# A change to a kernel

A Trainium2 kernel in Tile. Each change is traced through the code before it is run; then its result is given, and at the end why.

## The inputs

From the reference program:

~~~python
D_MODEL = 1024
BATCH = 1
SEQ = 1024
DEPTH = 2
N_EVEN = (DEPTH + 1) // 2
N_ODD = DEPTH // 2
ALPHA = (2 * DEPTH) ** 0.25
BETA = (8 * DEPTH) ** -0.25
LN_EPS = 1e-5
SC_WIDTH = D_MODEL
SC_KERNEL = 3
SSM_INNER = D_MODEL
SSM_HEADDIM = 64
SSM_HEADS = SSM_INNER // SSM_HEADDIM
SSM_GROUPS = 2
SSM_STATE = 128
SSM_CONV = 4
SSM_CHUNK = 128
SSM_XBC = SSM_INNER + 2 * SSM_GROUPS * SSM_STATE
MIX0_IN = 3 * SC_WIDTH + SSM_INNER + SSM_XBC + SSM_HEADS
MIX0_OUT = SC_WIDTH + SSM_INNER
FOX_HEADS = 16
FOX_HEADDIM = D_MODEL // FOX_HEADS
FOX_WIDTH = FOX_HEADS * FOX_HEADDIM
FOX_IN = 3 * FOX_WIDTH + FOX_HEADS
FOX_BLOCK = 128
D_FF = 2816
FFN_KERNEL = 3
kernel_name = 'hybrid_sconv_ssd_fox_deepnorm'
~~~

The reference program's inputs, by name, type and shape:

~~~text
x: float32 [1, 1024, 1024]
sc_ssm_w_in: float32 [1, 1024, 5648]
sc_conv_w: float32 [1, 3, 1024]
ssm_conv_w: float32 [1, 4, 1536]
ssm_conv_b: float32 [1, 1536]
ssm_dt_bias: float32 [1, 16]
ssm_a_log: float32 [1, 16]
ssm_d: float32 [1, 16]
ssm_norm_g: float32 [1, 1024]
sc_ssm_w_out: float32 [1, 2048, 1024]
fox_w_in: float32 [1, 1024, 3088]
fox_b_f: float32 [1, 16]
fox_w_out: float32 [1, 1024, 1024]
ffn_w_up: float32 [2, 1024, 5632]
ffn_conv_w: float32 [2, 3, 5632]
ffn_conv_b: float32 [2, 5632]
ffn_w_down: float32 [2, 2816, 1024]
ln_mix_g: float32 [2, 1024]
ln_mix_b: float32 [2, 1024]
ln_ffn_g: float32 [2, 1024]
ln_ffn_b: float32 [2, 1024]
~~~

## The kernel

This version passes the check below.

~~~python
import math
from contextlib import ExitStack
import concourse.bass as bass
import concourse.tile as tile
from concourse import mybir
from concourse._compat import with_exitstack
from concourse.masks import make_identity
F32 = mybir.dt.float32
F32R = mybir.dt.float32r
AF = mybir.ActivationFunctionType
ALU = mybir.AluOpType
PSUM = bass.MemoryType.PSUM
DRAM = bass.MemoryType.DRAM
P = 128
L = 1024
D = 1024
NT = L // P
KD = D // P
NH = 16
DFF = 2816
NFF = DFF // P
ALPHA = 4.0 ** 0.25
EPS = 1e-5
MASKED = 1e38
LAG = 1
VLAG = 2
FILL = 36
LEAD = -4
NPROJ = 4
class Net:
    def __init__(self, ctx, tc, io):
        self.ctx, self.tc, self.nc, self.io = ctx, tc, tc.nc, io
        pool = lambda name, **k: ctx.enter_context(tc.tile_pool(name=name, **k))
        self.const = pool("const", bufs=1)
        self.xp = pool("xT", bufs=1)
        self.wp = pool("w", bufs=1)
        self.ps = pool("ps", bufs=1, space=PSUM)
        self.mm_next = 0
        self.low_engine = self.nc.vector
        self.dr = pool("dr", bufs=1, space=DRAM)
        self.small = pool("small", bufs=4)
        self.consts()
    def mm_ps(self, among=(0, 1, 2)):
        n = among[self.mm_next % len(among)]
        self.mm_next += len(among) > 1
        return self.ps.tile([P, L], F32, tag=f"mm{n}", name="mm")
    def sm_ps(self):
        return self.ps.tile([P, 512], F32, tag="sm", name="sm", bufs=2)
    def consts(self):
        nc, c, io = self.nc, self.const, self.io
        self.ident = c.tile([P, P], F32, name="ident")
        make_identity(nc, self.ident)
        self.tri = c.tile([P, P], F32, name="tri")
        nc.gpsimd.memset(self.tri, 1.0)
        nc.gpsimd.affine_select(out=self.tri, in_=self.tri, compare_op=ALU.is_ge, fill=0.0,
                                base=0, pattern=[[1, P]], channel_multiplier=-1)
        self.ones = c.tile([P, P], F32, name="ones")
        nc.gpsimd.memset(self.ones, 1.0)
        self.nhalf = c.tile([P, 16], F32, name="nhalf")
        nc.gpsimd.memset(self.nhalf, -0.5)
    def params(self):
        nc, c, io = self.nc, self.const, self.io
        def load(name, shape, src):
            t = c.tile(shape, F32, name=name)
            nc.sync.dma_start(t, src)
            return t
        self.ffn_cw = load("ffn_cw", [P, 2, 44, 3], io["ffn_conv_w"])
        self.ffn_cb = load("ffn_cb", [P, 2, 44], io["ffn_conv_b"])
        self.sc_cw = load("sc_cw", [P, 8, 3], io["sc_conv_w"])
        self.ssm_cw = load("ssm_cw", [P, 12, 4], io["ssm_conv_w"])
        self.ssm_cb = load("ssm_cb", [P, 12], io["ssm_conv_b"])
        self.norm_g = load("norm_g", [P, 8], io["ssm_norm_g"])
        row = lambda a: a.broadcast_to([P, a.shape[-1]])
        self.dt_bias = load("dt_bias", [P, NH], row(io["ssm_dt_bias"]))
        self.a_log = load("a_log", [P, NH], row(io["ssm_a_log"]))
        self.d_skip = load("d_skip", [P, NH], row(io["ssm_d"]))
        self.b_f = load("b_f", [P, NH], row(io["fox_b_f"]))
    def split(self, high, low, src, engine=None):
        self.nc.scalar.copy(high, src)
        (engine or self.nc.vector).tensor_sub(low, src, high.bitcast(F32))
    def raw(self, src):
        t = self.wp.tile([P, D], F32, tag="wraw", name="wraw", bufs=2)
        self.nc.sync.dma_start(t, src)
        return t
    def weight(self, src, into=None):
        h, l = into or [self.wp.tile([P, D], F32R, tag=t, name=t, bufs=2) for t in ("wh", "wl")]
        self.split(h, l, self.raw(src), self.low_engine)
        return h, l
    def pair(self, pool, tag, bufs):
        return [pool.tile([P, D], F32R, tag=tag + x, name=tag + x, bufs=bufs) for x in "hl"]
    def new_xT(self):
        self.xh = self.xp.tile([P, KD, L], F32R, tag="xh", name="xh")
        self.xl = self.xp.tile([P, KD, L], F32R, tag="xl", name="xl")
        self.fresh = 3
    def project_steps(self, srcs, among=(0, 1, 2), each=48):
        nc = self.nc
        ws = [src if isinstance(src, (tuple, list)) else self.weight(src) for src in srcs]
        ps = [self.mm_ps(among) for _ in srcs]
        steps = [(k, t, n, half) for k in range(KD) for t in range(len(srcs)) for n in range(3) for half in range(2)]
        if len(srcs) == 1 and (self.fresh > 0 or len(among) == 1):
            self.fresh -= 1
            steps.sort(key=lambda s: s[3])
        for i, (k, t, n, half) in enumerate(steps):
            h, l = ws[t]
            w, x = ((h, self.xh), (h, self.xl), (l, self.xh))[n]
            hs = slice(half * 512, half * 512 + 512)
            nc.tensor.matmul(ps[t][:, hs], lhsT=w[:, k * P:(k + 1) * P], rhs=x[:, k, hs],
                             start=(k == 0 and n == 0), stop=(k == KD - 1 and n == 2))
            if i % each == each - 1:
                yield
        return ps
    def project(self, *srcs):
        steps = self.project_steps(srcs)
        while True:
            try:
                next(steps)
            except StopIteration as stop:
                return stop.value if len(srcs) > 1 else stop.value[0]
    def conv(self, out, ps, w, bias=None):
        nc = self.nc
        K = w.shape[-1]
        if bias is None:
            nc.scalar.activation(out, ps, AF.Copy, scale=w[:, K - 1:K])
        else:
            nc.scalar.activation(out, ps, AF.Identity, scale=w[:, K - 1:K], bias=bias)
        for s in range(1, K):
            nc.vector.scalar_tensor_tensor(out=out[:, s:], in0=ps[:, :L - s], scalar=w[:, K - 1 - s:K - s],
                                           in1=out[:, s:], op0=ALU.mult, op1=ALU.add)
    def down(self, ys, ws, evac, late=0):
        nc = self.nc
        n = len(ys)
        blocks = [range(3)] + [[i] for i in range(3, NT)] if late else [[i] for i in range(NT)]
        for block in blocks:
            ps = {i: self.mm_ps() for i in block}
            for js in (range(n - late), range(n - late, n)):
                for i in block:
                    for j in js:
                        (yh, yl), (wh, wl) = ys[j], ws[j]
                        for m, (y, w) in enumerate(((yh, wh), (yh, wl), (yl, wh))):
                            for hs in (slice(0, 512), slice(512, D)):
                                nc.tensor.matmul(ps[i][:, hs], lhsT=y[:, i * P:(i + 1) * P], rhs=w[:, hs],
                                                 start=(j == 0 and m == 0), stop=(j == n - 1 and m == 2))
            for i in block:
                evac(i, ps[i])
    def log1p_exp_neg_abs(self, x, tmp):
        nc, V = self.nc, self.nc.vector
        e, d, z, p = tmp
        nc.scalar.activation(e, x, AF.Abs)
        nc.scalar.activation(e, e, AF.Exp, scale=-1.0)
        V.tensor_scalar_add(d, e, 2.0)
        V.reciprocal(d, d)
        V.tensor_mul(d, d, e)
        V.tensor_mul(z, d, d)
        V.tensor_scalar_mul(p, z, 1.0 / 17)
        for c in (15, 13, 11, 9, 7, 5, 3):
            V.scalar_tensor_tensor(out=p, in0=p, scalar=1.0 / c, in1=z, op0=ALU.add, op1=ALU.mult)
        V.scalar_tensor_tensor(out=p, in0=p, scalar=1.0, in1=d, op0=ALU.add, op1=ALU.mult)
        return p
    def inv_sqrt(self, out, var, n):
        v = self.small.tile([P, n], F32, tag="isq", name="isq")
        self.nc.vector.tensor_scalar_add(v, var, EPS)
        self.nc.gpsimd.tensor_tensor(out, v, self.nhalf[:, :n], op=ALU.pow)
    def thin_weight(self, src, into):
        nc = self.nc
        raw = self.wp.tile([P, KD, P], F32, tag="wraw", name="wraw", bufs=2)
        nc.gpsimd.memset(raw, 0.0)
        nc.sync.dma_start(raw[:, :, :NH], src)
        self.split(*into, raw.rearrange("p k c -> p (k c)"))
        return into
    def token_major_16(self, ps, t):
        nc = self.nc
        nc.scalar.copy(t[:NH], ps[:NH])
        tp = self.sm_ps()
        for i in range(NT):
            nc.tensor.transpose(tp[:, i * NH:(i + 1) * NH], t[:NH, i * P:(i + 1) * P], self.ident[:NH, :NH])
        return tp
    def ln_params(self, pool, g, b, tag=None):
        t = [pool.tile([P, D], F32, name=n, **(dict(tag=tag, bufs=2) if tag else {})) for n in ("lng", "lnb")]
        for x, src in zip(t, (g, b)):
            self.nc.sync.dma_start(x, src.broadcast_to([P, D]))
        return t
    def layer_norm(self, r, ps, rsum, lg, lb):
        nc, V = self.nc, self.nc.vector
        t = lambda name: self.small.tile([P, 1], F32, tag=name, name=name)
        nm, sq, rs = t("nm"), t("sq"), t("rs")
        V.tensor_scalar_mul(nm, rsum, -1.0 / D)
        nc.scalar.activation(ps, r, AF.Square, bias=nm, accum_out=sq)
        V.scalar_tensor_tensor(out=r, in0=r, scalar=nm, in1=lg, op0=ALU.add, op1=ALU.mult)
        V.tensor_scalar(sq, sq, 1.0 / D, EPS, op0=ALU.mult, op1=ALU.add)
        nc.gpsimd.tensor_tensor(rs, sq, self.nhalf[:, :1], op=ALU.pow)
        V.scalar_tensor_tensor(out=r, in0=r, scalar=rs, in1=lb, op0=ALU.mult, op1=ALU.add)
    def to_xT(self, i, r):
        nc = self.nc
        ts = slice(i * P, (i + 1) * P)
        for q in range(2):
            ps = self.sm_ps()
            for k in range(4):
                nc.tensor.transpose(ps[:, k * P:(k + 1) * P], r[:, (4 * q + k) * P:(4 * q + k + 1) * P], self.ident)
            ks = slice(4 * q, 4 * q + 4)
            self.split(self.xh[:, ks, ts], self.xl[:, ks, ts], ps.rearrange("p (k t) -> p k t", k=4))
    def ffn(self, layer, r, last):
        nc, tc, io = self.nc, self.tc, self.io
        xh, xl = self.xh, self.xl
        with tc.tile_pool(name=f"ffn{layer}", bufs=1) as fp:
            lg, lb = self.ln_params(fp, io["ln_ffn_g"][layer], io["ln_ffn_b"][layer])
            rsum = self.small.tile([P, NT], F32, tag="rsum", name="rsum", bufs=1)
            def up(j):
                t = []
                for c in (j, NFF + j):
                    ps = self.project(io["ffn_w_up"][layer, c])
                    a = fp.tile([P, L], F32, tag="ug", name="ug", bufs=4)
                    self.conv(a, ps, self.ffn_cw[:, layer, c], self.ffn_cb[:, layer, c:c + 1])
                    t.append(a)
                u, g = t
                nc.scalar.activation(g, g, AF.Silu)
                nc.vector.tensor_mul(u, u, g)
                h, l = self.pair(fp, "y", 4)
                self.split(h, l, u)
                return h, l
            ys = []
            groups = [range(g, g + 2) for g in range(0, NFF - 4, 2)] + [range(NFF - 4, NFF)]
            for group in groups:
                first, final = group[0] == 0, group[-1] == NFF - 1
                while len(ys) < min(group[-1] + 2, NFF):
                    ys.append(up(len(ys)))
                ws = []
                for n, j in enumerate(group):
                    into = self.pair(fp, "w", 3) if n < 3 else \
                        [fp.tile([P, D], F32R, tag="ug", name="w" + x, bufs=4) for x in "hl"]
                    ws.append(self.weight(io["ffn_w_down"][layer, j], into))
                if final and not last:
                    self.new_xT()
                def evac(i, ps):
                    nc.vector.scalar_tensor_tensor(out=r[i], in0=r[i], scalar=ALPHA if first else 1.0, in1=ps,
                                                   op0=ALU.mult, op1=ALU.add,
                                                   **({"accum_out": rsum[:, i:i + 1]} if final else {}))
                    if final:
                        self.layer_norm(r[i], ps, rsum[:, i:i + 1], lg, lb)
                        if last:
                            nc.sync.dma_start(io["out"][i * P:(i + 1) * P, :], r[i])
                        else:
                            self.to_xT(i, r[i])
                self.down([ys[j] for j in group], ws, evac, late=1 if final else 0)
    def mixer0(self):
        nc, tc, io = self.nc, self.tc, self.io
        V = nc.vector
        win = io["sc_ssm_w_in"]
        self.new_xT()
        self.fresh = 0
        first = []
        for k in range(KD):
            if k < 2:
                first.append(self.weight(win[32 + k]))
            raw = self.rp.tile([P, L], F32, tag=f"r{k}", name="xraw")
            nc.sync.dma_start(raw, io["xT"][k])
            self.split(self.xh[:, k, :], self.xl[:, k, :], raw)
        ya_d = self.dr.tile([8, P, L], F32, name="ya_d")
        acs_d = self.dr.tile([P, P], F32, name="acs_d")
        u_d = self.dr.tile([8, P, L], F32, name="u_d")
        with ExitStack() as s1:
            cq = s1.enter_context(tc.tile_pool(name="cq", bufs=1))
            xs = [self.rp.tile([P, D], F32, tag=f"r{c}", name=f"xs{c}") for c in range(NT)]
            with ExitStack() as s2:
                sp = s2.enter_context(tc.tile_pool(name="ssd", bufs=1))
                thin = self.thin_weight(io["sc_ssm_w_dt"], [cq.tile([P, D], F32R, tag="q", name="w16", bufs=2) for _ in "hl"])
                third = self.weight(win[34], [sp.tile([P, D], F32R, tag="R", name="w34", bufs=3) for _ in "hl"])
                started = self.project(*first)
                self.params()
                sm = lambda name: sp.tile([P, P], F32, name=name)
                chead = lambda a: a.rearrange("p (c h) -> p c h", h=NH)
                over_c = lambda a: a.unsqueeze(1).broadcast_to([P, NT, NH])
                dps = self.token_major_16(self.project(thin), cq.tile([P, L], F32, tag="cv", name="t16", bufs=2))
                dtr, dt, dta = sm("dtr"), sm("dt"), sm("dta")
                V.tensor_add(chead(dtr), chead(dps[:, :P]), over_c(self.dt_bias))
                lp = self.log1p_exp_neg_abs(dtr, [sm(n) for n in ("e", "d", "z", "p")])
                V.tensor_scalar_max(dtr, dtr, 0.0)
                V.scalar_tensor_tensor(out=dt, in0=lp, scalar=2.0, in1=dtr, op0=ALU.mult, op1=ALU.add)
                ea = self.small.tile([P, NH], F32, tag="ea", name="ea", bufs=1)
                nc.scalar.activation(ea, self.a_log, AF.Exp)
                V.scalar_tensor_tensor(out=chead(dta), in0=chead(dt), scalar=-1.0, in1=over_c(ea),
                                       op0=ALU.mult, op1=ALU.mult)
                aps = self.sm_ps()
                nc.tensor.matmul(aps[:, :P], lhsT=self.tri, rhs=dta, start=True, stop=True)
                acs, eacs, cd, dtd = sm("acs"), sm("eacs"), sm("cd"), sm("dtd")
                V.tensor_copy(acs, aps[:, :P])
                nc.scalar.activation(eacs, aps[:, :P], AF.Exp)
                tps = self.sm_ps()
                nc.tensor.matmul(tps[:, :P], lhsT=self.ones, rhs=dta, start=True, stop=True)
                nc.scalar.activation(cd, tps[:, :P], AF.Exp)
                V.tensor_sub(dtd, tps[:, :P], acs)
                nc.scalar.activation(dtd, dtd, AF.Exp)
                V.tensor_mul(dtd, dtd, dt)
                rps = self.sm_ps()
                nc.tensor.transpose(rps[:, :P], acs, self.ident)
                acsT = sm("acsT")
                V.tensor_copy(acsT, rps[:, :P])
                nc.sync.dma_start(acs_d, acsT)
                bch, cch, btok = [], [], []
                for j in range(12):
                    ps = started[j] if j < 2 else self.project(third if j == 2 else win[32 + j])
                    if j < 8:
                        a = cq.tile([P, L], F32, tag="cv", name="cv", bufs=2)
                    else:
                        a = sp.tile([P, L], F32, name=f"bc{j}")
                        (bch if j < 10 else cch).append(a)
                    self.conv(a, ps, self.ssm_cw[:, j], self.ssm_cb[:, j:j + 1])
                    nc.scalar.activation(a, a, AF.Silu)
                    if j >= 10:
                        continue
                    if j >= 8:
                        b = sp.tile([P, L], F32, name=f"btok{j - 8}")
                        btok.append(b)
                    for q in range(2):
                        tp = self.sm_ps()
                        for c in range(4):
                            nc.tensor.transpose(tp[:, c * P:(c + 1) * P], a[:, (4 * q + c) * P:(4 * q + c + 1) * P], self.ident)
                        if j >= 8:
                            nc.scalar.copy(b[:, q * 512:q * 512 + 512], tp)
                        else:
                            for c in range(4):
                                nc.scalar.copy(xs[4 * q + c][:, j * P:(j + 1) * P], tp[:, c * P:(c + 1) * P])
                state = [None, None]
                def ssd(c, g):
                    cs = slice(c * P, (c + 1) * P)
                    gs = slice(g * 512, g * 512 + 512)
                    hs = slice(c * NH + g * 8, c * NH + g * 8 + 8)
                    heads = lambda a: a.rearrange("p (h d) -> p h d", h=8)
                    per_head = lambda a, n: a[:, hs].unsqueeze(2).broadcast_to([P, 8, n])
                    xc = xs[c][:, gs]
                    R = sp.tile([P, L], F32, tag="R", name="R", bufs=3)
                    nc.sync.dma_start(R, acs_d[hs, :].rearrange("h t -> (h t)").unsqueeze(0).broadcast_to([P, L]))
                    for h in range(8):
                        V.tensor_scalar(R[:, h * P:(h + 1) * P], R[:, h * P:(h + 1) * P],
                                        acs[:, hs.start + h:hs.start + h + 1], 0.0, op0=ALU.subtract, op1=ALU.min)
                    nc.scalar.activation(R, R, AF.Exp)
                    cps = self.sm_ps()
                    nc.tensor.matmul(cps[:, :P], lhsT=bch[g][:, cs], rhs=cch[g][:, cs], start=True, stop=True)
                    cb = sp.tile([P, P], F32, tag="cb", name="cb", bufs=2)
                    V.tensor_mul(cb, cps[:, :P], self.tri)
                    V.tensor_mul(heads(R), heads(R), cb.unsqueeze(1).broadcast_to([P, 8, P]))
                    xdt = sp.tile([P, 512], F32, tag="xdt", name="xdt", bufs=2)
                    V.tensor_mul(heads(xdt), heads(xc), per_head(dt, 64))
                    yps = self.sm_ps()
                    for h in range(8):
                        nc.tensor.matmul(yps[:, h * 64:(h + 1) * 64], lhsT=R[:, h * P:(h + 1) * P],
                                         rhs=xdt[:, h * 64:(h + 1) * 64], start=True, stop=True)
                    if c < NT - 1:
                        xdd = sp.tile([P, 512], F32, tag="xdd", name="xdd", bufs=2)
                        V.tensor_mul(heads(xdd), heads(xc), per_head(dtd, 64))
                        sps = self.sm_ps()
                        nc.tensor.matmul(sps, lhsT=btok[g][:, cs], rhs=xdd, start=True, stop=True)
                    V.tensor_mul(heads(xc), heads(xc), self.d_skip[:, g * 8:g * 8 + 8].unsqueeze(2).broadcast_to([P, 8, 64]))
                    V.tensor_add(xc, xc, yps)
                    if c > 0:
                        ops = self.sm_ps()
                        nc.tensor.matmul(ops, lhsT=cch[g][:, cs], rhs=state[g], start=True, stop=True)
                        yo = sp.tile([P, 512], F32, tag="yo", name="yo", bufs=2)
                        V.tensor_mul(heads(yo), heads(ops), per_head(eacs, 64))
                        V.tensor_add(xc, xc, yo)
                    if c < NT - 1:
                        S = sp.tile([P, 512], F32, tag=f"S{g}", name=f"S{g}", bufs=2)
                        if c == 0:
                            V.tensor_copy(S, sps)
                        else:
                            V.tensor_mul(heads(S), heads(state[g]), per_head(cd, 64))
                            V.tensor_add(S, S, sps)
                        state[g] = S
                for j in range(8):
                    ps = self.project(win[8 + j])
                    cc = cq.tile([P, L], F32, tag="cv", name="cv", bufs=2)
                    nc.scalar.copy(cc, ps)
                    ps = self.project(win[16 + j])
                    V.tensor_mul(cc, cc, ps)
                    q = cq.tile([P, L], F32, tag="q", name="q", bufs=2)
                    self.conv(q, cc, self.sc_cw[:, j])
                    ps = self.project(win[j])
                    V.tensor_mul(q, q, ps)
                    nc.sync.dma_start(ya_d[j], q)
                    for g in range(2):
                        ssd(j, g)
            qps = self.sm_ps()
            for j in range(8):
                ps = self.project(win[24 + j])
                u = cq.tile([P, L], F32, tag="cv", name="u", bufs=2)
                nc.scalar.activation(u, ps, AF.Silu)
                for q in range(2):
                    tp = self.sm_ps()
                    hs = slice(q * 512, q * 512 + 512)
                    for c in range(4):
                        nc.tensor.transpose(tp[:, c * P:(c + 1) * P], xs[4 * q + c][:, j * P:(j + 1) * P], self.ident)
                    V.tensor_mul(u[:, hs], u[:, hs], tp)
                nc.sync.dma_start(u_d[j], u)
                sq = cq.tile([P, L], F32, tag="q", name="sq", bufs=2)
                nc.scalar.activation(sq, u, AF.Square)
                if j % 4 == 0:
                    total = sq
                else:
                    V.tensor_add(total, total, sq)
                if j % 4 == 3:
                    for i in range(NT):
                        n = j // 4 * NT + i
                        nc.tensor.matmul(qps[:, n:n + 1], lhsT=total[:, i * P:(i + 1) * P],
                                         rhs=self.ones[:, 0:1], start=True, stop=True)
            ms = self.small.tile([P, 16], F32, tag="ms", name="ms", bufs=1)
            V.tensor_scalar_mul(ms, qps[:, :16], 1.0 / 512)
            rstd = self.const.tile([P, 16], F32, name="rstd")
            self.inv_sqrt(rstd, ms, 16)
            r = [self.rp.tile([P, D], F32, tag=f"r{i}", name=f"r{i}") for i in range(NT)]
            for i in range(NT):
                nc.sync.dma_start(r[i], io["x"][i * P:(i + 1) * P, :])
            op = s1.enter_context(tc.tile_pool(name="op", bufs=1))
            lg, lb = self.ln_params(cq, io["ln_mix_g"][0], io["ln_mix_b"][0], "q")
            rsum = self.small.tile([P, NT], F32, tag="rsum", name="rsum", bufs=1)
            spare = [self.xp.tile([P, KD, L], F32R, tag=t, name="y" + t) for t in ("xh", "xl")]
            for g in range(4):
                final = g == 3
                ys, ws = [], []
                for j in range(4 * g, 4 * g + 4):
                    h, l = self.pair(op, "y", 4) if g % 3 == 0 else [t[:, j - 4, :] for t in spare]
                    raw = self.raw(ya_d[j] if j < 8 else u_d[j - 8])
                    if j < 8:
                        self.split(h, l, raw)
                    else:
                        gcol = self.norm_g[:, j - 8:j - 7]
                        nc.scalar.activation(h, raw, AF.Copy, scale=gcol)
                        V.scalar_tensor_tensor(out=l, in0=raw, scalar=gcol, in1=h.bitcast(F32),
                                               op0=ALU.mult, op1=ALU.subtract)
                    ys.append((h, l))
                    ws.append(self.weight(io["sc_ssm_w_out"][j], self.pair(op, "w", 4) if j % 6 < 4 else None))
                if final:
                    self.new_xT()
                def evac(i, ps):
                    if g == 0:
                        V.scalar_tensor_tensor(out=r[i], in0=r[i], scalar=ALPHA, in1=ps, op0=ALU.mult, op1=ALU.add)
                    elif g == 1:
                        V.tensor_add(r[i], r[i], ps)
                    else:
                        k = (g - 2) * NT + i
                        V.scalar_tensor_tensor(out=r[i], in0=ps, scalar=rstd[:, k:k + 1], in1=r[i],
                                               op0=ALU.mult, op1=ALU.add,
                                               **({"accum_out": rsum[:, i:i + 1]} if final else {}))
                    if final:
                        self.layer_norm(r[i], ps, rsum[:, i:i + 1], lg, lb)
                        self.to_xT(i, r[i])
                self.down(ys, ws, evac)
        return r
    def attention(self, r_in):
        nc, tc, io = self.nc, self.tc, self.io
        V = nc.vector
        win = io["fox_w_in"]
        x_d = self.x_d = self.dr.tile([L, D], F32, name="x_d")
        o_d = self.o_d = self.dr.tile([8, P, L], F32, name="o_d")
        cum_d = self.dr.tile([NH, NT, P], F32, name="cum_d")
        for i in range(NT):
            nc.sync.dma_start(x_d[i * P:(i + 1) * P, :], r_in[i])
        with tc.tile_pool(name="fox", bufs=1) as fp:
            scratch = [t[:, n * P:(n + 1) * P] for t in
                       [self.rp.tile([P, L], F32, tag=f"r{k}", name="scratch") for k in (6, 7)] for n in range(5)]
            tmp = scratch.pop
            mask = tmp()
            nc.gpsimd.memset(mask, 0.0)
            nc.gpsimd.affine_select(out=mask, in_=mask, compare_op=ALU.is_ge, fill=MASKED,
                                    base=0, pattern=[[-1, P]], channel_multiplier=1)
            maskr = fp.tile([P, P], F32R, name="maskr")
            V.tensor_copy(maskr, mask)
            identr = fp.tile([P, P], F32R, name="identr")
            V.tensor_copy(identr, self.ident)
            fps = self.token_major_16(self.project(self.thin_weight(io["fox_w_f"], [self.rp.tile([P, D], F32R, tag=f"r{k}", name="w16") for k in (3, 4)])), self.rp.tile([P, L], F32, tag="r5", name="t16"))
            fl = tmp()
            chead = lambda a: a.rearrange("p (c h) -> p c h", h=NH)
            V.tensor_add(chead(fl), chead(fps[:, :P]), self.b_f.unsqueeze(1).broadcast_to([P, NT, NH]))
            lp = self.log1p_exp_neg_abs(fl, [tmp() for _ in range(4)])
            V.tensor_scalar_min(fl, fl, 0.0)
            lf = tmp()
            V.scalar_tensor_tensor(out=lf, in0=lp, scalar=-2.0, in1=fl, op0=ALU.mult, op1=ALU.add)
            cps = self.sm_ps()
            before = tmp()
            V.memset(before[:, :NH], 0.0)
            for i in range(NT - 1):
                V.tensor_add(before[:, (i + 1) * NH:(i + 2) * NH], before[:, i * NH:(i + 1) * NH], lf[:, i * NH:(i + 1) * NH])
            nc.tensor.matmul(cps[:, :P], lhsT=self.tri, rhs=lf, start=True, stop=False)
            nc.tensor.matmul(cps[:, :P], lhsT=self.ones, rhs=before, start=False, stop=True)
            cum = tmp()
            V.tensor_copy(cum, cps[:, :P])
            tps = self.sm_ps()
            nc.tensor.transpose(tps[:, :P], cum, self.ident)
            cumT = tmp()
            V.tensor_copy(cumT, tps[:, :P])
            for i in range(NT):
                nc.sync.dma_start(cum_d[:, i, :], cumT[i * NH:(i + 1) * NH, :])
            half = [slice(0, 512), slice(512, L)]
            sides = [(slice(0, 64), slice(64, P)), (slice(64, P), slice(0, 64))]
            heads = {}
            tiles, singles = {}, [t[:, h] for t in [self.mm_ps((n,)) for n in range(3)] for h in half]
            places, banks = singles[:NPROJ], singles[NPROJ:]
            def evacuations(pr, kind, n, ps):
                h = half[n]
                if n == 0:
                    if kind == "v":
                        tiles["vc"] = fp.tile([P, L], F32, tag="vc", name="vc", bufs=1)
                        tiles["v"] = fp.tile([P, NT, 2, P], F32R, tag="v", name="v", bufs=2)
                    elif kind == "k":
                        tiles["kl"] = fp.tile([P, L], F32R, tag="kl", name="kl", bufs=2)
                        tiles["kh"] = [fp.tile([P, L], F32R, tag="kh", name="kh", bufs=3) for _ in range(2)]
                    else:
                        tiles["q"] = [fp.tile([P, L], F32R, tag="q", name="q", bufs=3) for _ in range(2)]
                if kind == "v":
                    vc, v = tiles["vc"], tiles["v"]
                    nc.scalar.copy(vc[:, h], ps)
                    yield
                    for c in range(4):
                        nc.tensor.transpose(ps[:, c * P:(c + 1) * P], vc[:, (4 * n + c) * P:(4 * n + c + 1) * P], self.ident)
                    tv = ps.rearrange("p (c e d) -> p c e d", c=4, e=2)
                    for e in range(2):
                        yield
                        self.split(v[:, 4 * n:4 * n + 4, e, 0:64], v[:, 4 * n:4 * n + 4, e, 64:128], tv[:, :, e, :])
                    return
                for e, (a, b) in enumerate(sides):
                    if kind == "k":
                        kh, kl = tiles["kh"][e], tiles["kl"]
                        self.split(kh[a, h], kl[a, h], ps[a])
                        nc.scalar.copy(kh[b, h], ps[a])
                    else:
                        q = tiles["q"][e]
                        nc.scalar.activation(q[a, h], ps[a], AF.Copy, scale=-0.125)
                        V.scalar_tensor_tensor(out=q[b, h], in0=ps[a], scalar=-0.125, in1=q[a, h].bitcast(F32),
                                               op0=ALU.mult, op1=ALU.subtract)
                    if e == 0:
                        yield
                if kind == "q" and n == 1:
                    heads[pr] = tiles["q"], tiles["kh"], tiles["kl"], tiles["v"]
            def projections():
                work = [(pr, kind, base + pr) for pr in range(8) for kind, base in (("v", 16), ("k", 8), ("q", 0))]
                ready, pending = self.weight(win[work[0][2]]), iter(())
                for u, (pr, kind, _) in enumerate(work):
                    w, ready = ready, None
                    for n in range(2):
                        place = places.pop(0)
                        for m in range(KD * 3):
                            k, t = divmod(m, 3)
                            a, x = ((w[0], self.xh), (w[0], self.xl), (w[1], self.xh))[t]
                            nc.tensor.matmul(place, lhsT=a[:, k * P:(k + 1) * P], rhs=x[:, k, half[n]],
                                             start=(m == 0), stop=(m == KD * 3 - 1))
                            if m % 4 == 3:
                                next(pending, None)
                                yield
                            if m == 0 and n == 0 and u + 1 < len(work):
                                ready = self.weight(win[work[u + 1][2]])
                        for _ in pending:
                            pass
                        places.append(place)
                        pending = evacuations(pr, kind, n, place)
                for _ in pending:
                    yield
            ring = {}
            def rotating(name, slots):
                n = ring[name] = ring.get(name, -1) + 1
                pool, tag = slots[n % len(slots)]
                return pool.tile([P, L], F32, tag=tag, name=name)
            def next_bank():
                banks.append(banks.pop(0))
                return banks[-1]
            bias, probs, scale, out = {}, {}, {}, {}
            def scores(pr, e, i):
                q, kh, kl, _ = heads[pr]
                n = (i + 1) * P
                ts = slice(i * P, n)
                es = slice(e * 64, e * 64 + 64)
                if i == 0:
                    cb = bias[pr, e] = rotating("cb", [(self.rp, "r7"), (fp, "cb1")])
                    nc.sync.dma_start(cb, cum_d[2 * pr + e].rearrange("c t -> (c t)").unsqueeze(0).broadcast_to([P, L]))
                cb = bias[pr, e]
                parts = [(slice(b, min(b + 512, n)), next_bank()) for b in range(0, n, 512)]
                for m, (a, k) in enumerate(((q[e], kh[e]), (q[e][es], kl[es]))):
                    for bs, ps in parts:
                        nc.tensor.matmul(ps[:, :bs.stop - bs.start], lhsT=a[:, ts], rhs=k[:, bs], start=(m == 0),
                                         stop=(m == 1 and bs.stop < n))
                w = ts.start % 512
                nc.tensor.matmul(parts[-1][1][:, w:w + P], lhsT=identr, rhs=maskr, start=False, stop=True)
                s = probs[pr, e, i] = rotating("s", [(self.rp, "r4"), (self.rp, "r5"), (fp, "s2")])
                mn = self.small.tile([P, 1], F32, tag="mn", name="mn")
                for bs, ps in parts:
                    V.tensor_tensor_reduce(out=s[:, bs], in0=ps[:, :bs.stop - bs.start], in1=cb[:, bs], op0=ALU.add,
                                           op1=ALU.min, scale=1.0, scalar=mn if bs.start else 3e38, accum_out=mn)
                sm = self.small.tile([P, 1], F32, tag="sum", name="sum", bufs=8)
                nc.scalar.activation(s[:, :n], s[:, :n], AF.Exp, scale=-1.0, bias=mn, accum_out=sm)
                V.reciprocal(sm, sm)
                scale[pr, e, i] = sm
            def weigh(pr, e, i):
                g = i // 2
                if i % 2 == 0:
                    out[pr, e, g] = [self.rp.tile([P, 4, 256], F32R, tag=f"r{n}", name="p") if g % 2 == 0 else
                                     fp.tile([P, 4, 256], F32R, tag="p", name="p", bufs=4)
                                     for n in range(2 * (g // 2 + 1))]
                pt, s = out[pr, e, g], probs.pop((pr, e, i))
                for b in range(0, i + 1, 4):
                    m = min(4, i + 1 - b)
                    tp = self.sm_ps()
                    for c in range(m):
                        nc.tensor.transpose(tp[:, c * P:(c + 1) * P], s[:, (b + c) * P:(b + c + 1) * P], self.ident)
                    tv = tp[:, :m * P].rearrange("p (c t) -> p c t", c=m)
                    cs = slice(i % 2 * P, i % 2 * P + P)
                    self.split(pt[b // 2][:, :m, cs], pt[b // 2 + 1][:, :m, cs], tv)
            def values(pr, e, g):
                v = heads[pr][3]
                pt = out.pop((pr, e, g))
                if (e, g) == (0, 0):
                    out[pr] = self.rp.tile([P, L], F32, tag="r6", name="o")
                o = out[pr]
                ops = self.sm_ps()
                for j in range(2 * g + 2):
                    cs = slice(P if j == 2 * g + 1 else 0, 256)
                    for m in range(2):
                        nc.tensor.matmul(ops[:, cs], lhsT=v[:, j, e, :], rhs=pt[j // 4 * 2 + m][:, j % 4, cs],
                                         start=(j == 0 and m == 0), stop=(j == 2 * g + 1 and m == 1))
                for i in range(2):
                    sm = scale.pop((pr, e, 2 * g + i))
                    nc.tensor.transpose(ops[:, 256 + i * P:256 + (i + 1) * P], sm.broadcast_to([P, P]), self.ident)
                ot = fp.tile([64, 256], F32, tag="ot", name="ot", bufs=2)
                nc.scalar.copy(ot, ops[64:128, :256])
                V.tensor_add(ot, ops[0:64, :256], ot)
                V.tensor_mul(o[e * 64:e * 64 + 64, g * 256:g * 256 + 256], ops[0:64, 256:], ot)
                if (e, g) == (1, 3):
                    if pr < 7:
                        nc.sync.dma_start(o_d[pr], out.pop(pr))
                    else:
                        lefts[7] = places_of(7)
                        self.split(*lefts[7][0], out.pop(pr))
            def output_projection():
                yh, yl = [self.xp.tile([P, KD, L], F32R, tag=t, name="y" + t) for t in ("xh", "xl")]
                for j in range(4):
                    self.split(yh[:, j, :], yl[:, j, :], self.raw(o_d[j]))
                    yield
                    self.weight(io["fox_w_out"][j], (yh[:, 4 + j, :], yl[:, 4 + j, :]))
                    yield
                for i in range(NT):
                    x = self.raw(x_d[i * P:(i + 1) * P, :])
                    for h in half:
                        place = places.pop(0)
                        places.append(place)
                        for m in range(12):
                            j, t = divmod(m, 3)
                            y, w = ((yh, yh), (yh, yl), (yl, yh))[t]
                            nc.tensor.matmul(place, lhsT=y[:, j, i * P:(i + 1) * P], rhs=w[:, 4 + j, h],
                                             start=(m == 0), stop=(m == 11))
                            if m % 4 == 3:
                                yield
                        V.scalar_tensor_tensor(out=x[:, h], in0=x[:, h], scalar=ALPHA, in1=place, op0=ALU.mult, op1=ALU.add)
                    nc.sync.dma_start(x_d[i * P:(i + 1) * P, :], x)
                    if i in rests:
                        j = rests[i]
                        y, w = lefts[j] = places_of(j)
                        self.split(*y, self.raw(o_d[j]))
                        yield
                        self.weight(io["fox_w_out"][j], w)
            lefts, rests = {}, {1: 4, 3: 5, 5: 6}
            def places_of(j):
                own = lambda tag, bufs: fp.tile([P, L], F32R, tag=tag, name="late", bufs=bufs)
                if j == 4:
                    t = [self.wp.tile([P, D], F32R, tag=t, name="late", bufs=2) for _ in range(2) for t in ("wh", "wl")]
                elif j == 5:
                    t = [own("q", 3), own("kh", 3), own("kl", 2), own("vc", 1)]
                elif j == 6:
                    v = fp.tile([P, 2, L], F32R, tag="v", name="late", bufs=2)
                    t = [own("q", 3), own("kh", 3), v[:, 0], v[:, 1]]
                else:
                    t = [own("p", 4), own("p", 4), own("kl", 2), own("q", 3)]
                return t[:2], t[2:]
            items = [(pr, e, i) for pr in range(8) for e in range(2) for i in range(NT)]
            filler, owed, rate = projections(), LEAD, FILL
            for n in range(len(items) + VLAG):
                if n < len(items):
                    pr, e, i = items[n]
                    while pr not in heads:
                        next(filler, None)
                    if items[n] == (7, 0, 0):
                        for _ in filler:
                            pass
                        filler, rate = output_projection(), 56
                    scores(*items[n])
                    owed += rate * (i + 1) / 72
                    while owed >= 1:
                        next(filler, None)
                        owed -= 1
                if 0 <= n - LAG < len(items):
                    weigh(*items[n - LAG])
                if n >= VLAG and items[n - VLAG][2] % 2:
                    pr, e, i = items[n - VLAG]
                    values(pr, e, i // 2)
            for _ in filler:
                pass
            self.weight(io["fox_w_out"][7], lefts[7][1])
            ys, ws = zip(*(lefts[j] for j in range(4, 8)))
            r = [self.rp.tile([P, D], F32, tag=f"r{i}", name=f"r{i}") for i in range(NT)]
            for i in range(NT):
                nc.sync.dma_start(r[i], x_d[i * P:(i + 1) * P, :])
            lg, lb = [fp.tile([P, D], F32, tag=t, name=t) for t in ("s2", "cb1")]
            nc.sync.dma_start(lg, io["ln_mix_g"][1].broadcast_to([P, D]))
            nc.sync.dma_start(lb, io["ln_mix_b"][1].broadcast_to([P, D]))
            rsum = self.small.tile([P, NT], F32, tag="rsum", name="rsum", bufs=1)
            self.new_xT()
            def evac(i, ps):
                V.scalar_tensor_tensor(out=r[i], in0=r[i], scalar=1.0, in1=ps, op0=ALU.mult, op1=ALU.add,
                                       accum_out=rsum[:, i:i + 1])
                self.layer_norm(r[i], ps, rsum[:, i:i + 1], lg, lb)
                self.to_xT(i, r[i])
            self.down(ys, ws, evac, late=1)
        return r
    def run(self):
        self.rp = self.ctx.enter_context(self.tc.tile_pool(name="r", bufs=1))
        r = self.mixer0()
        self.ffn(0, r, False)
        r = self.attention(r)
        self.ffn(1, r, True)
@with_exitstack
def trunk(ctx, tc, io):
    Net(ctx, tc, io).run()
def _inputs(a):
    import numpy as np
    c = np.ascontiguousarray
    cols = lambda w: c(w.reshape(8, P, -1, P).transpose(2, 1, 0, 3).reshape(-1, P, D))
    rows = lambda w: c(w.reshape(-1, P, w.shape[-1]))
    by_ch = lambda w: c(w.reshape(-1, w.shape[-1] // P, P).transpose(2, 1, 0))
    thin = lambda w: c(w.reshape(8, P, NH).transpose(1, 0, 2))
    x = a["x"][0]
    w0, w1 = a["sc_ssm_w_in"][0], a["fox_w_in"][0]
    return {
        "x": c(x),
        "xT": c(x.T.reshape(8, P, L)),
        "sc_ssm_w_in": cols(w0[:, :5632]),
        "sc_ssm_w_dt": thin(w0[:, 5632:]),
        "sc_conv_w": by_ch(a["sc_conv_w"][0]),
        "ssm_conv_w": by_ch(a["ssm_conv_w"][0]),
        "ssm_conv_b": c(a["ssm_conv_b"][0].reshape(12, P).T),
        "ssm_dt_bias": c(a["ssm_dt_bias"]),
        "ssm_a_log": c(a["ssm_a_log"]),
        "ssm_d": c(a["ssm_d"]),
        "ssm_norm_g": c(a["ssm_norm_g"][0].reshape(8, P).T),
        "sc_ssm_w_out": rows(a["sc_ssm_w_out"][0]),
        "fox_w_in": cols(w1[:, :3072]),
        "fox_w_f": thin(w1[:, 3072:]),
        "fox_b_f": c(a["fox_b_f"]),
        "fox_w_out": rows(a["fox_w_out"][0]),
        "ffn_w_up": c(np.stack([cols(w) for w in a["ffn_w_up"]])),
        "ffn_conv_w": c(np.stack([by_ch(w) for w in a["ffn_conv_w"]], 1)),
        "ffn_conv_b": c(a["ffn_conv_b"].reshape(2, 44, P).transpose(2, 0, 1)),
        "ffn_w_down": c(np.stack([rows(w) for w in a["ffn_w_down"]])),
        "ln_mix_g": c(a["ln_mix_g"][:, None]),
        "ln_mix_b": c(a["ln_mix_b"][:, None]),
        "ln_ffn_g": c(a["ln_ffn_g"][:, None]),
        "ln_ffn_b": c(a["ln_ffn_b"][:, None]),
    }
def build(arrays):
    import concourse.bacc as bacc
    nc = bacc.Bacc("TRN2", target_bir_lowering=False, num_devices=1)
    io = {n: nc.dram_tensor(f"in_{n}", a.shape, mybir.dt.from_np(a.dtype), kind="ExternalInput").ap()
          for n, a in arrays.items()}
    io["out"] = nc.dram_tensor("out", (L, D), F32, kind="ExternalOutput").ap()
    with tile.TileContext(nc) as tc:
        trunk(tc, io)
    return nc
def kernel(**inputs):
    import numpy as np
    from concourse.bass_utils import run_bass_kernel_spmd
    arrays = _inputs({n: np.asarray(a) for n, a in inputs.items()})
    nc = build(arrays)
    r = run_bass_kernel_spmd(nc, [{f"in_{n}": a for n, a in arrays.items()}], core_ids=[0])
    return r.results[0]["out"].reshape(1, L, D)
~~~

## The check

Each version is built for the chip and then run in the instruction-level simulator with its race detector on. The run must end, and the outputs must be finite and agree with the reference within bounds. A version can fail by a data race, a semaphore race, a deadlock, NaN or inf, wrong values, a read of memory that it has not written, or a refusal by the build. The simulator fills memory that was never written with NaN and refuses most reads of bytes that still belong to an earlier tile. Tile gives a tile its slot at its first write; tiles of one tag take their slots in the order in which the code first writes them, while other ready work may be reordered; a deadlock over slots is found when the kernel is built.

## Change 1, to the kernel above

~~~diff
--- before.py
+++ after.py
@@ -22,11 +22,13 @@
 ALPHA = 4.0 ** 0.25
 EPS = 1e-5
 MASKED = 1e38
-LAG = 1
-VLAG = 2
+LAG = 2
+VLAG = 4
 FILL = 36
 LEAD = -4
 NPROJ = 4
+ISM = 0
+PCUT = 0
 class Net:
     def __init__(self, ctx, tc, io):
         self.ctx, self.tc, self.nc, self.io = ctx, tc, tc.nc, io
@@ -40,7 +42,7 @@
         self.dr = pool("dr", bufs=1, space=DRAM)
         self.small = pool("small", bufs=4)
         self.consts()
-    def mm_ps(self, among=(0, 1, 2)):
+    def mm_ps(self, among=(0, 1)):
         n = among[self.mm_next % len(among)]
         self.mm_next += len(among) > 1
         return self.ps.tile([P, L], F32, tag=f"mm{n}", name="mm")
@@ -92,7 +94,7 @@
         self.xh = self.xp.tile([P, KD, L], F32R, tag="xh", name="xh")
         self.xl = self.xp.tile([P, KD, L], F32R, tag="xl", name="xl")
         self.fresh = 3
-    def project_steps(self, srcs, among=(0, 1, 2), each=48):
+    def project_steps(self, srcs, among=(0, 1), each=48):
         nc = self.nc
         ws = [src if isinstance(src, (tuple, list)) else self.weight(src) for src in srcs]
         ps = [self.mm_ps(among) for _ in srcs]
@@ -129,7 +131,7 @@
     def down(self, ys, ws, evac, late=0):
         nc = self.nc
         n = len(ys)
-        blocks = [range(3)] + [[i] for i in range(3, NT)] if late else [[i] for i in range(NT)]
+        blocks = [range(2)] + [[i] for i in range(2, NT)] if late else [[i] for i in range(NT)]
         for block in blocks:
             ps = {i: self.mm_ps() for i in block}
             for js in (range(n - late), range(n - late, n)):
@@ -491,8 +493,8 @@
             half = [slice(0, 512), slice(512, L)]
             sides = [(slice(0, 64), slice(64, P)), (slice(64, P), slice(0, 64))]
             heads = {}
-            tiles, singles = {}, [t[:, h] for t in [self.mm_ps((n,)) for n in range(3)] for h in half]
-            places, banks = singles[:NPROJ], singles[NPROJ:]
+            tiles, singles = {}, [t[n][:, h] for t in [[self.mm_ps((n,)) for n in range(2)]] for n, h in ((0, half[0]), (1, half[0]), (0, half[1]), (1, half[1]))]
+            places, wide = singles[:NPROJ], self.mm_ps((2,))
             def evacuations(pr, kind, n, ps):
                 h = half[n]
                 if n == 0:
@@ -570,22 +572,22 @@
                     cb = bias[pr, e] = rotating("cb", [(self.rp, "r7"), (fp, "cb1")])
                     nc.sync.dma_start(cb, cum_d[2 * pr + e].rearrange("c t -> (c t)").unsqueeze(0).broadcast_to([P, L]))
                 cb = bias[pr, e]
-                parts = [(slice(b, min(b + 512, n)), next_bank()) for b in range(0, n, 512)]
+                ps = self.sm_ps() if i < ISM else wide
+                parts = [slice(b, min(b + 512, n)) for b in range(0, n, 512)]
                 for m, (a, k) in enumerate(((q[e], kh[e]), (q[e][es], kl[es]))):
-                    for bs, ps in parts:
-                        nc.tensor.matmul(ps[:, :bs.stop - bs.start], lhsT=a[:, ts], rhs=k[:, bs], start=(m == 0),
+                    for bs in parts:
+                        nc.tensor.matmul(ps[:, bs], lhsT=a[:, ts], rhs=k[:, bs], start=(m == 0),
                                          stop=(m == 1 and bs.stop < n))
-                w = ts.start % 512
-                nc.tensor.matmul(parts[-1][1][:, w:w + P], lhsT=identr, rhs=maskr, start=False, stop=True)
-                s = probs[pr, e, i] = rotating("s", [(self.rp, "r4"), (self.rp, "r5"), (fp, "s2")])
+                nc.tensor.matmul(ps[:, ts], lhsT=identr, rhs=maskr, start=False, stop=True)
+                s = probs[pr, e, i] = rotating("s", [(self.rp, "r4"), (self.rp, "r5"), (fp, "s2"), (fp, "s3")])
                 mn = self.small.tile([P, 1], F32, tag="mn", name="mn")
-                for bs, ps in parts:
-                    V.tensor_tensor_reduce(out=s[:, bs], in0=ps[:, :bs.stop - bs.start], in1=cb[:, bs], op0=ALU.add,
-                                           op1=ALU.min, scale=1.0, scalar=mn if bs.start else 3e38, accum_out=mn)
+                V.tensor_tensor_reduce(out=s[:, :n], in0=ps[:, :n], in1=cb[:, :n], op0=ALU.add, op1=ALU.min,
+                                       scale=1.0, scalar=3e38, accum_out=mn)
                 sm = self.small.tile([P, 1], F32, tag="sum", name="sum", bufs=8)
                 nc.scalar.activation(s[:, :n], s[:, :n], AF.Exp, scale=-1.0, bias=mn, accum_out=sm)
                 V.reciprocal(sm, sm)
-                scale[pr, e, i] = sm
+                h = n // 2 if PCUT else n
+                nc.gpsimd.tensor_tensor(s[:, :n], s[:, :n], sm.broadcast_to([P, n]), op=ALU.mult)
             def weigh(pr, e, i):
                 g = i // 2
                 if i % 2 == 0:
@@ -613,13 +615,9 @@
                     for m in range(2):
                         nc.tensor.matmul(ops[:, cs], lhsT=v[:, j, e, :], rhs=pt[j // 4 * 2 + m][:, j % 4, cs],
                                          start=(j == 0 and m == 0), stop=(j == 2 * g + 1 and m == 1))
-                for i in range(2):
-                    sm = scale.pop((pr, e, 2 * g + i))
-                    nc.tensor.transpose(ops[:, 256 + i * P:256 + (i + 1) * P], sm.broadcast_to([P, P]), self.ident)
                 ot = fp.tile([64, 256], F32, tag="ot", name="ot", bufs=2)
                 nc.scalar.copy(ot, ops[64:128, :256])
-                V.tensor_add(ot, ops[0:64, :256], ot)
-                V.tensor_mul(o[e * 64:e * 64 + 64, g * 256:g * 256 + 256], ops[0:64, 256:], ot)
+                V.tensor_add(o[e * 64:e * 64 + 64, g * 256:g * 256 + 256], ops[0:64, :256], ot)
                 if (e, g) == (1, 3):
                     if pr < 7:
                         nc.sync.dma_start(o_d[pr], out.pop(pr))
@@ -653,7 +651,7 @@
                         self.split(*y, self.raw(o_d[j]))
                         yield
                         self.weight(io["fox_w_out"][j], w)
-            lefts, rests = {}, {1: 4, 3: 5, 5: 6}
+            lefts, rests = {}, {2: 4, 4: 5, 6: 6}
             def places_of(j):
                 own = lambda tag, bufs: fp.tile([P, L], F32R, tag=tag, name="late", bufs=bufs)
                 if j == 4:
@@ -676,7 +674,7 @@
                     if items[n] == (7, 0, 0):
                         for _ in filler:
                             pass
-                        filler, rate = output_projection(), 56
+                        filler, rate = output_projection(), 62
                     scores(*items[n])
                     owed += rate * (i + 1) / 72
                     while owed >= 1:
~~~

### Trace

1. Hunks in order.
- `LAG` 1→2 and `VLAG` 2→4: delay `weigh` and `values`. `ISM` and `PCUT` are new and both 0.
- `mm_ps` default `among=(0, 1)`: ordinary PSUM tiles rotate over tags mm0 and mm1.
- `project_steps` gets the same default.
- `down`: the late first block is `range(2)`.
- `singles`: four halves of mm0 and mm1; `wide` is one mm2 tile; `banks` disappears.
- `scores`: writes `wide`, reduces once over `:n`, adds tag s3, and multiplies by `sm` on gpsimd.
- `values`: the scale transposes and the multiply are removed.
- `rests` becomes {2: 4, 4: 5, 6: 6}; the output-projection rate goes 56→62.

2. SBUF with s3, per partition. xT is 65536 bytes, w 24576 (three tags, two 4 KiB slots each), r 32768. The fox pool: maskr and identr 1024, vc 4096, v 16384, kl 8192, kh 12288, q 12288, cb1, s2 and s3 12288, p 16384, ot 2048; sum 84992. Const is about 3712 and small about 1184. Total: 65536+24576+32768+84992+3712+1184 = 212768. The Trainium skill's SBUF page gives about 208 KiB usable, 212992 bytes. It fits, but only by a narrow margin that depends on padding.

3. `s` ring. `scores(n)` writes slot n%4, last used by item n-4. That item is weighed in iteration n-2, so its reader comes earlier in code. For p: g=1's `values` runs at offset 3+4=7 and g=3's `weigh` starts at 6+2=8. g=3's `values` runs at 11, the next side's g=1 `weigh` at 12. For r0 to r3: g=2's `values` runs at 9, the next g=0 `weigh` at 10. All close.

4. v has two slots. The first split of v[2] falls on filler call 81. Head 1 starts at call 74, and 7 more calls are owed after i=4 (15/2=7.5), which is iteration 20. `values(0,1,3)` is emitted in iteration 19, so head 0's v has its last reader before that.

5. Is `late` storage for j=6 requested before head 7's e=0 q and kh tiles have had their last read? The generator makes 8 calls of loading and 6 per i, plus one each after i=2 and i=4. The split for j=6 therefore falls on call 53. At rate 62, one side gets 31 calls, so call 53 comes in e=1, after `scores(7,0,7)`. The slots are released by then.

6. Operands of the new `scores`. Matmul outputs `ps[:, bs]` are at most 512 fp32 columns, starting at 0 or 512, so one bank each. Each bank gets its own `start=(m == 0)`, and the mask matmul adds in the bank already written. The reduce has one PSUM input (`ps`) and one SBUF input (`cb`), within the VectorE limit of one tensor input from PSUM. The gpsimd multiply has only SBUF operands. Scaling probabilities before `values` is the same arithmetic as scaling after. `next_bank` names the missing `banks` but is no longer called.

7. `down` with `range(2)`: `ps = {i: self.mm_ps() for i in block}` takes two consecutive numbers, hence one mm0 and one mm1 tile. Both can be open at once. Closed.

8. Which other code holds several `mm_ps` tiles across a later request? Before the change, three tags allowed two held and one passing. In `mixer0`, `started = self.project(*first)` has two sources. `ps = [self.mm_ps(among) for _ in srcs]` starts with `mm_next`=0, so started[0] is mm0, started[1] is mm1, and `mm_next` becomes 2. Neither is evacuated there.

9. The next PSUM request of this kind is `self.project(thin)` inside `dps = self.token_major_16(...)`. Its number is `among[2 % 2]` = 0, so mm0. Each mm tag has one slot (`bufs=1`), and that slot belongs to started[0]. Before the change the number was 2%3=2, a free slot.

10. When is started[0] released? Its only reader is in the later loop: `ps = started[j] if j < 2 else ...`, then `self.conv(a, ps, ...)` at j=0. Could the scheduler move that conv ahead of the thin projection, since it does not read thin data? The conv's parameters come from `self.params()` DMAs, which do not wait for thin. Its output is `a = cq.tile([P, L], F32, tag="cv", name="cv", bufs=2)`.

11. Tag cv is shared with the `t16` tile passed to `token_major_16`: `cq.tile([P, L], F32, tag="cv", name="t16", bufs=2)`. Its first write is `nc.scalar.copy(t[:NH], ps[:NH])`, which reads the thin projection's PSUM tile. In code this comes before the j=0 conv, so in tag order t16 is first written before `a`. Although cv has two slots, the conv may not take one ahead of t16.

12. The chain is closed: the thin matmuls need mm0; mm0 needs the j=0 conv finished; the conv's first write to cv needs t16 first written; t16's copy needs the thin matmuls. No reordering breaks it, because first writes within a tag keep code order. started[1] in mm1 does not help, since the thin tile is tagged mm0.

13. Forecast. The attention hunks trace clean apart from a narrow space margin, which the byte sum says fits. The fault is the reduced default rotation meeting the two projections held open at the start of `mixer0`. It is certain on every schedule and found while slots are assigned, before any data is computed. A deadlock over slots at build is expected.

Verdict before the run: it deadlocks (chance of passing: 4 in 100).

### Result

The version deadlocked.

~~~text
DeadlockException: Deadlock detected!
Tile mm_281 (needed by I-282, InstMatmult from kernel.py::109) is waiting for a slot of tag 'mm0' of pool 'ps' (bufs=1); all of that tag's slots are held by mm_163.
Tile mm_436 (needed by I-437, InstMatmult from kernel.py::109) is waiting for a slot of tag 'mm1' of pool 'ps' (bufs=1); all of that tag's slots are held by mm_164.
Tile wraw_827 (needed by I-828, InstDMACopy from kernel.py::85) is waiting for a slot of tag 'wraw' (without tag= or offset=, a tile's tag is its name) of pool 'w' (bufs=2); all of that tag's slots are held by wraw_669, wraw_748.
Tile wh_667 (needed by I-671, InstTensorCopy from kernel.py::81) is waiting for a slot of tag 'wh' (without tag= or offset=, a tile's tag is its name) of pool 'w' (bufs=2); all of that tag's slots are held by wh_509, wh_588.
If the tiles on a line above must be live at the same time, raise bufs= for their tag or give some of them another tag.
  line 764, in kernel: nc = build(arrays)
  line 757, in build: with tile.TileContext(nc) as tc:
~~~

## Trying a fix

Steps 8 to 12 found this fault: the waiting `mm_281` is the thin projection's tile, and `mm_163` and `mm_164` are `started[0]` and `started[1]`. This repair gives thin a free tag; mm2 is otherwise unused in `mixer0` and keeps the default rotation at two.

~~~diff
--- before.py
+++ after.py
@@ -112,6 +112,6 @@
                 yield
         return ps
-    def project(self, *srcs):
-        steps = self.project_steps(srcs)
+    def project(self, *srcs, among=(0, 1)):
+        steps = self.project_steps(srcs, among)
         while True:
             try:
@@ -272,5 +272,5 @@
                 chead = lambda a: a.rearrange("p (c h) -> p c h", h=NH)
                 over_c = lambda a: a.unsqueeze(1).broadcast_to([P, NT, NH])
-                dps = self.token_major_16(self.project(thin), cq.tile([P, L], F32, tag="cv", name="t16", bufs=2))
+                dps = self.token_major_16(self.project(thin, among=(2,)), cq.tile([P, L], F32, tag="cv", name="t16", bufs=2))
                 dtr, dt, dta = sm("dtr"), sm("dt"), sm("dta")
                 V.tensor_add(chead(dtr), chead(dps[:, :P]), over_c(self.dt_bias))
~~~

Thin takes mm2 without advancing `mm_next`, so j=2 asks for mm0 after the j=0 conv has released it. The one-tag branch only sorts matmuls by half, and each half keeps its own start and stop. In attention, `wide` takes mm2 long after thin's copy. The p, s and v rings and the late tiles recount as closed. The remaining risks are the narrow SBUF margin and a fault in attention that the deadlock hid. Chance of passing: 88 in 100.

The patched version passed the check.

The run confirms that mm2 frees the thin projection and that the s3 space fits and the attention hunks pass together; no hunk was tested alone, and the patched version was not run on a chip. It cures the fault for the check, gives up no part of the change and keeps the default at two. The forecast's "only sorts matmuls by half" is false: `self.fresh -= 1` also runs, harmlessly, taking 0 to -1. A separate tag for `t16` could also break the cycle, given space.

## Why change 1 failed

The rule that decides the case is in the check's statement: tiles of one tag are first written in the order in which the code writes them. A second free cv slot therefore cannot let the j=0 conv pass `t16`. Before the change the third tag protected these lines: two projections could stay held while thin took the number 2 % 3 = 2.

On a chip. The build stops while the instructions are being ordered, so no program exists and nothing reaches a chip.

The trace in hindsight. Steps 8 to 12 decided it and hold: two projections held, 2 % 2 = 0 for thin, and the cv order that keeps the conv behind `t16`. The first message confirms the mm0 wait; it prints no cv line, so that link rests on the stated tag-order rule. It adds the wait of mm_436 for mm1, the j=2 projection with number 3 % 2 = 1, which the trace did not follow.

The pass of the patched version bears out step 13's forecast that the attention hunks are clean. It keeps tag s3, so step 2's 212768 bytes against about 208 KiB did fit. Calls 74 and 81 in step 4 and call 53 in step 5 also stand on a recount. Step 6's "the same arithmetic" is too strong: scaling before `values` is equal in exact arithmetic, but the fp32 rounding differs, and the pass shows only that the outputs stay within the check's bounds.

To carry over. When a change shrinks a rotation of single-slot PSUM tags, list every place that holds several of those tiles and take the next request modulo the new count. Then check whether the holder's reader depends on the waiting work, through its data or because it must first write a tag that the waiting work writes earlier in code.
